# A change to a kernel

A Trainium2 kernel in raw Bass. Each change is traced through the code before it is run; then its result is given, and at the end why.

## The inputs

From the reference program:

~~~python
D_MODEL = 1024
BATCH = 1
SEQ = 1024
DEPTH = 2
DEC_BATCH = 8
DEC_SEQ = 4
PAST_LEN = 4096
PAGE_SIZE = 128
D_CONV_A = D_MODEL // 2
D_CONV_B = D_MODEL // 2
CONV_A_WIDTH = 31
CONV_B_WIDTH = 3
N_HEADS = 8
Q_LORA = 384
KV_LORA = 256
QK_NOPE = 128
QK_ROPE = 64
V_DIM = 128
ROPE_THETA = 10000.0
SM_SCALE = (QK_NOPE + QK_ROPE) ** -0.5
Q_BLOCK = 128
D_FF = -(-8 * D_MODEL // (3 * 256)) * 256
N_CONV_LAYERS = (DEPTH + 1) // 2
N_MLA_LAYERS = DEPTH // 2
RMS_EPS = 1e-6
LN_EPS = 1e-5
kernel_name = "hybrid_conformer_shortconv_mla_decoder_step"
~~~

The reference program's inputs, by name, type and shape:

~~~text
x_prompt: float32 [1, 1024, 1024]
x_sample: float32 [8, 4, 1024]
state_conv_a: float32 [1, 8, 30, 512]
state_conv_b: float32 [1, 8, 2, 512]
cache_kv_latent: float32 [1, 320, 128, 256]
cache_k_rope: float32 [1, 320, 128, 64]
page_table: int32 [8, 32]
mix_pre_gain: float32 [2, 1024]
mix_post_gain: float32 [2, 1024]
ffn_pre_gain: float32 [2, 1024]
ffn_post_gain: float32 [2, 1024]
w_ffn_gate: float32 [2, 1024, 2816]
w_ffn_up: float32 [2, 1024, 2816]
w_ffn_down: float32 [2, 2816, 1024]
w_in_conv: float32 [1, 1024, 2560]
conv_a_w: float32 [1, 31, 512]
conv_a_b: float32 [1, 512]
ln_a_gain: float32 [1, 512]
ln_a_bias: float32 [1, 512]
conv_b_w: float32 [1, 3, 512]
w_out_conv: float32 [1, 1024, 1024]
w_in_mla: float32 [1, 1024, 704]
q_norm_gain: float32 [1, 384]
w_uq: float32 [1, 384, 1536]
kv_norm_gain: float32 [1, 256]
w_uk: float32 [1, 256, 8, 128]
w_uv: float32 [1, 256, 8, 128]
w_o_mla: float32 [1, 1024, 1024]
~~~

## The kernel

This version passes the check below. Parts that the changes do not touch are left out, as marked.

~~~python
from contextlib import ExitStack
import numpy as np
import concourse.bass as bass
from concourse import mybir
F32 = mybir.dt.float32
F32R = mybir.dt.float32r
I32 = mybir.dt.int32
U32 = mybir.dt.uint32
ALU = mybir.AluOpType
ACT = mybir.ActivationFunctionType
AX_X = mybir.AxisListType.X
P = 128
SEQ, DEC_BATCH, DEC_SEQ = 1024, 8, 4
SAMPLE = DEC_BATCH * DEC_SEQ
TOKENS = SEQ + SAMPLE
GROUPS = 3
GW = TOKENS // GROUPS
D = 1024
DC = D // P
# ... lines 20 to 22 left out
CC = CHAN // P
TAPS_A, TAPS_B = 31, 3
PAD_A, PAD_B = TAPS_A - 1, TAPS_B - 1
HEADS = 8
Q_LORA, KV_LORA, ROPE, NOPE, VDIM = 384, 256, 64, 128, 128
QC, LC = Q_LORA // P, KV_LORA // P
QT = SEQ // P
PAGE, PAGES = 128, 32
RUN = 32
# ... lines 32 to 35 left out
ROW_MIX_PRE, ROW_MIX_POST, ROW_FFN_PRE, ROW_FFN_POST = 0, 16, 32, 48
# ... lines 37 to 39 left out
ROW_LN_B = ROW_LN_G + CC
ROW_QN = ROW_LN_B + CC
ROW_KVN = ROW_QN + QC
PARAM_ROWS = ROW_KVN + LC
TAP_ROWS = TAPS_A * CC
def group(t):
    return slice(t * GW, (t + 1) * GW)
# ... lines 47 to 60 left out
        mm = pe.matmul(out, w_lo(k), x_hi(k), start=False, stop=(k == chunks - 1))
# ... lines 62 to 64 left out
class Norm:
    SQUARES, ROWS = DC * GW, 2 * GW
    def __init__(self, nc, ctx, c, tag, rounds, space=None):
# ... lines 68 to 72 left out
        self.units = [(g, *rounds[r]) for g, r in order]
        sem = lambda n: nc.alloc_semaphore(f"{n}_{tag}")
        squares, rows = space or [ctx.enter_context(nc.sbuf_tensor(f"norm_{n}_{tag}", [P, size], F32))[:]
# ... lines 76 to 81 left out
        self.rstd_set, self.scaled = sem("rstd_set"), sem("scaled")
# ... lines 83 to 107 left out
    def act(self, act, weights=lambda: None):
        c, last = self.c, len(self.units) - 1
        def square(u, j):
# ... lines 111 to 114 left out
            g, _, src, _, _, _ = self.units[u]
            a, b = self.halves(u)[j]
            act.activation(self.squares[j][:, 0:b - a, :], src[:, a:b, group(g)], ACT.Square).then_inc(self.squared, 1)
        def split(u):
            g, kind, _, chunks, _, dst = self.units[u]
# ... lines 120 to 143 left out
    def pe(self, pe):
        for u, unit in enumerate(self.units):
            for j, (a, b) in enumerate(self.halves(u)):
                pe.wait_ge(self.squared, 2 * u + j + 1)
                if u and j == 0:
                    pe.wait_ge(self.root_set, u)
                for k in range(b - a):
                    mm = pe.matmul(self.total[:], self.c.ones[:], self.squares[j][:, k, :], start=(a + k == 0),
                                   stop=(a + k == unit[3] - 1))
                mm.then_inc(self.half_summed, 1)
    def dve(self, dve):
        c, last = self.c, len(self.units) - 1
        for u, (g, kind, src, chunks, col, dst) in enumerate(self.units):
# ... lines 157 to 177 left out
        for u, (g, kind, _, chunks, _, dst) in enumerate(self.units):
# ... lines 179 to 183 left out
        for u, (g, kind, _, chunks, _, dst) in enumerate(self.units):
# ... lines 185 to 189 left out
class LayerNorm:
    def __init__(self, nc, ctx, c, tag):
        self.c = c
        sb = lambda n, s: ctx.enter_context(nc.sbuf_tensor(f"ln_{n}", s, F32))
        sem = lambda n: nc.alloc_semaphore(f"ln_{n}")
# ... lines 195 to 198 left out
        self.root_set, self.rstd_set, self.scaled, self.silu_done = map(sem, ("root_set", "rstd_set", "scaled", "silu_done"))
# ... lines 200 to 203 left out
    def pe(self, pe):
        c = self.c
        def total(g):
            if g:
                pe.wait_ge(self.mean_set, g)
            for k in range(CC):
                mm = pe.matmul(self.total[:], c.ones[:], c.acc[:, k, group(g)], start=(k == 0), stop=(k == CC - 1))
            mm.then_inc(self.summed, 1)
        def total_squares(g):
            pe.wait_ge(self.squared, g + 1)
            if g:
                pe.wait_ge(self.root_set, g)
            for k in range(CC):
                mm = pe.matmul(self.total2[:], c.ones[:], self.squares[g % 2][:, k, :], start=(k == 0), stop=(k == CC - 1))
            mm.then_inc(self.summed2, 1)
        total(0)
        for g in range(GROUPS):
            if g + 1 < GROUPS:
                total(g + 1)
            total_squares(g)
# ... lines 224 to 282 left out
class Split:
# ... lines 284 to 286 left out
    def act(self, act, weights):
        weights()
        for g in range(GROUPS):
            act.copy(self.c.hi[:, :, group(g)], self.c.acc[:, :, group(g)]).then_inc(self.hi_set, 1)
    def wait_group(self, eng, g):
        eng.wait_ge(self.lo_set, g + 1)
    def pe(self, pe):
        pass
    def dve(self, dve):
        c = self.c
        for g in range(GROUPS):
            dve.wait_ge(self.hi_set, g + 1)
            dve.tensor_tensor(c.lo[:, :, group(g)], c.acc[:, :, group(g)], c.hi[:, :, group(g)].bitcast(F32),
                              ALU.subtract).then_inc(self.lo_set, 1)
# ... lines 301 to 305 left out
def load_stage(nc, c, t):
    with ExitStack() as ctx:
        sb = lambda n, s, d=F32: ctx.enter_context(nc.sbuf_tensor(n, s, d))
        sem = lambda n: nc.alloc_semaphore(n)
        rows = [sb(f"token_rows{j}", [P, D]) for j in range(2)]
# ... lines 311 to 315 left out
        bank = [ctx.enter_context(nc.psum_tensor(f"turn{j}", [P, 512], F32)) for j in range(4)]
# ... lines 317 to 319 left out
        turned, kept = sem("block_turned"), sem("block_kept")
        small_turned, small_kept = sem("small_turned"), sem("small_kept")
        block = ctx.enter_context(nc.Block())
# ... lines 323 to 341 left out
        def _(sp):
            sp.dma_start(c.ident[:], t["ident"]).then_inc(consts_landed, 16)
            def step(i, first):
                for j in range(2):
                    if not first:
                        sp.wait_ge(turned, 4 * i - 2 + 2 * j)
                    sp.dma_start(rows[j][:], x[2 * i + j]).then_inc(landed[j], 16)
            peeled(sp, QT // 2, step)
        @block.scalar
        def _(act):
# ... lines 352 to 366 left out
            def step(i, first):
                for j in range(2):
                    act.wait_ge(turned, 4 * i + 2 * j + 2)
                    act.copy(c.y[:, 4:8, bass.ts(2 * i + j, P)],
                             bank[2 * j + 1][:].rearrange("p (k n) -> p k n", k=4)).then_inc(kept, 1)
            peeled(act, QT // 2, step)
        @block.gpsimd
        def _(pool):
            pool.memset(c.ones[:], 1.0).then_inc(ones_set, 1)
            for j, eps in enumerate((RMS_EPS, LN_EPS)):
                pool.memset(c.eps[:, j:j + 1], eps).then_inc(ones_set, 1)
        @block.vector
        def _(dve):
            def step(i, first):
                for j in range(2):
                    dve.wait_ge(turned, 4 * i + 2 * j + 1)
                    dve.tensor_copy(c.y[:, 0:4, bass.ts(2 * i + j, P)],
                                    bank[2 * j][:].rearrange("p (k n) -> p k n", k=4)).then_inc(small_kept, 1)
            peeled(dve, QT // 2, step)
            for n, (dst, b, w, v) in enumerate(small_out):
                dve.wait_ge(small_turned, n + 1)
                dve.tensor_copy(dst, v(bank[b])).then_inc(small_kept, 1)
        @block.tensor
        def _(pe):
            pe.wait_ge(consts_landed, 16)
            def step(i, first):
                for j in range(2):
                    pe.wait_ge(landed[j], 16 * i + 16)
                    for half in range(2):
                        if not first:
                            if half == 0:
                                pe.wait_ge(small_kept, 2 * i + j - 1)
                            else:
                                pe.wait_ge(kept, 2 * i + j - 1)
                        for k in range(4):
                            mm = pe.transpose(bank[2 * j + half][:, k * P:(k + 1) * P],
                                              rows[j][:, (4 * half + k) * P:(4 * half + k + 1) * P], c.ident[:])
                        mm.then_inc(turned, 1)
            peeled(pe, QT // 2, step)
            pe.wait_ge(small_landed, 16 * 14)
            pe.wait_ge(kept, QT)
            for n, (b, pieces) in enumerate(small_in):
                pe.wait_ge(small_kept, QT + max(0, n - 1))
# ... lines 410 to 423 stand in the diff
        sem = lambda n: nc.alloc_semaphore(f"{n}_{tag}")
        sb = lambda n, d: [ctx.enter_context(nc.sbuf_tensor(f"{n}{j}_{tag}", [P, DC, P], d)) for j in range(2)]
        raw, w_hi, w_lo = sb("raw", F32), sb("w_hi", F32R), sb("w_lo", F32R)
        bank = [[ctx.enter_context(nc.psum_tensor(f"out{j}{g}_{tag}", [P, GW], F32)) for g in range(GROUPS)] for j in range(2)]
        norm = before(nc, ctx, c, tag) if before else norm and Norm(nc, ctx, c, tag, norm)
        landed = [sem(f"weights{j}_landed") for j in range(2)]
        hi_set = [sem(f"weights{j}_hi") for j in range(2)]
        lo_set = [sem(f"weights{j}_lo") for j in range(2)]
        done = [sem(f"product{j}_done") for j in range(2)]
        kept = [sem(f"product{j}_kept") for j in range(2)]
        block = ctx.enter_context(nc.Block())
        w_view = w.rearrange("(k p) n -> p k n", p=P)
        tail = [(j, x) for j, x in enumerate(widths[2 * pairs:])]
        def tiles(eng, one, around_first=lambda weights: weights()):
            def step(q, first):
                for j in range(2):
                    one(q, j, P, first)
            around_first(lambda: step(0, True))
            with eng.Fori(1, pairs) as q:
                step(q, False)
            for j, width in tail:
                one(pairs, j, width, False, twice and j == len(tail) - 1)
        @block.sync
        def _(sp):
            def load(q, j, width, first, double=False):
                if not first:
                    sp.wait_ge(lo_set[j], q)
                if double:
                    for i in range(2):
                        sp.dma_start(raw[j][:, :, i * ROPE:(i + 1) * ROPE], w_view[:, :, bass.ds((2 * q + j) * P, ROPE)]).then_inc(landed[j], 16)
                else:
                    sp.dma_start(raw[j][:, :, 0:width], w_view[:, :, bass.ds((2 * q + j) * P, width)]).then_inc(landed[j], 16)
            tiles(sp, load)
        @block.scalar
        def _(act):
            def round_hi(q, j, width, first, double=False):
                act.wait_ge(landed[j], 16 * q + (32 if double else 16))
                if not first:
                    act.wait_ge(done[j], 3 * q)
                act.copy(w_hi[j][:, :, 0:width], raw[j][:, :, 0:width]).then_inc(hi_set[j], 1)
            tiles(act, round_hi, lambda weights: norm.act(act, weights))
        @block.gpsimd
        def _(pool):
            def rest(q, j, width, first, double=False):
                pool.wait_ge(hi_set[j], q + 1)
                pool.tensor_tensor(w_lo[j][:, :, 0:width], raw[j][:, :, 0:width], w_hi[j][:, :, 0:width].bitcast(F32),
                                   ALU.subtract).then_inc(lo_set[j], 1)
            tiles(pool, rest, lambda weights: norm.pool(pool, weights))
        @block.tensor
        def _(pe):
            if norm:
                norm.pe(pe)
            def product(q, j, width, first, double=False):
                pe.wait_ge(lo_set[j], q + 1)
                for g in range(GROUPS):
                    if not first:
                        pe.wait_ge(kept[j], 3 * q - 2 + g)
                    elif norm and j == 0:
                        norm.wait_group(pe, g)
                    split_product(pe, bank[j][g][0:width, :], lambda k: w_hi[j][:, k, 0:width], lambda k: w_lo[j][:, k, 0:width],
                                  lambda k: c.hi[:, k, group(g)], lambda k: c.lo[:, k, group(g)], DC).then_inc(done[j], 1)
            tiles(pe, product)
        @block.vector
        def _(dve):
            if norm:
                norm.dve(dve)
                norm.wait_group(dve, GROUPS - 1)
            def keep(q, j, width, first, double=False):
                for g in range(GROUPS):
                    dve.wait_ge(done[j], 3 * q + g + 1)
                    dve.tensor_copy(dst[0:width, 2 * q + j, group(g)], bank[j][g][0:width, :]).then_inc(kept[j], 1)
            tiles(dve, keep)
def conv_stage(nc, c, t, mix):
    A_GATE, A_VAL, B_GATE, C_GATE, B_IN = range(5)
    column = {A_VAL: 0, A_GATE: 1, B_GATE: 2, C_GATE: 3, B_IN: 4}
    with ExitStack() as ctx:
        sb = lambda n, s, d=F32: ctx.enter_context(nc.sbuf_tensor(n, s, d))
        sem = lambda n: nc.alloc_semaphore(n)
        SLOT = (0, 1, 0, 1, 2)
        raw, w_hi, w_lo = ([sb(f"{n}{j}", [P, DC, P], d) for j in range(3)] for n, d in (("raw_in", F32), ("w_in_hi", F32R), ("w_in_lo", F32R)))
# ... lines 504 to 509 left out
        bank = [[ctx.enter_context(nc.psum_tensor(f"proj{j}{g}", [P, 512], F32)) for g in range(GROUPS)] for j in range(2)]
# ... lines 511 to 516 left out
        norm = Norm(nc, ctx, c, "mix0", [("pre", c.y, DC, ROW_MIX_PRE, c.acc)], space=(gates[:, 0:Norm.SQUARES], gates[:, Norm.SQUARES:Norm.SQUARES + Norm.ROWS]))
        turned, turned_kept, stored = sem("state_turned"), sem("state_kept"), sem("state_stored")
        block = ctx.enter_context(nc.Block())
# ... lines 520 to 527 left out
        def _(sp):
            def step(i, first):
                for s in range(5):
                    if s in (B_GATE, C_GATE):
                        sp.wait_ge(lo_set[s - 2], i + 1)
                    elif not first:
                        sp.wait_ge(lo_set[s + 2 if s < 2 else s], i)
                    sp.dma_start(raw[SLOT[s]][:], w_view[:, :, bass.ds(column[s] * CHAN + i * P, P)]).then_inc(landed[s], 16)
            for i in range(CC):
                step(i, i == 0)
            sp.wait_ge(turned_kept, len(pieces))
            new = {n: t[n].rearrange("l b w c -> (l b w) c") for n in t if n.startswith("new_conv")}
            for out, (_, _, rows) in zip((new["new_conv_a_prompt"], new["new_conv_a_sample"][0:SA // 2, :], new["new_conv_a_sample"][SA // 2:SA, :],
                                          new["new_conv_b_prompt"], new["new_conv_b_sample"]), pieces):
                sp.dma_start(out, rows).then_inc(stored, 16)
            sp.wait_ge(stored, 16 * len(pieces))
# ... lines 544 to 695 left out
def ffn_stage(nc, c, layer, t, norm):
    NB = DC * GROUPS
    PAIRS = FC // 2
    with ExitStack() as ctx:
        sb = lambda n, s, d=F32: ctx.enter_context(nc.sbuf_tensor(f"{n}{layer}", s, d))
        sem = lambda n: nc.alloc_semaphore(f"{n}{layer}")
        ps = lambda n, s: ctx.enter_context(nc.psum_tensor(f"{n}{layer}", s, F32))
        names = ("gate", "up")
        raw, w_hi, w_lo = ({n: sb(f"{what}_{n}", [P, DC, P], d)[:] for n in names}
# ... lines 705 to 709 left out
        norm = Norm(nc, ctx, c, f"ffn{layer}", norm, space=(down_space[:, 0:Norm.SQUARES], hidden[:, 0:Norm.ROWS]))
# ... lines 711 to 717 left out
        block = ctx.enter_context(nc.Block())
# ... lines 719 to 721 left out
        def _(sp):
            def load(name, f, first):
                if not first:
                    sp.wait_ge(lo_set[name], f)
                sp.dma_start(raw[name], view[name][:, :, bass.ds(f * P, P)]).then_inc(landed[name], 16)
            def step(q, first, last):
                load("gate", 2 * q + 1, False)
                load("up", 2 * q + 1, False)
                if first:
                    sp.wait_ge(norm.scaled, len(norm.units))
                else:
                    sp.wait_ge(lo_set["down"], q)
                sp.dma_start(down_space[:, 0:2 * D].rearrange("p (j n) -> p j n", j=2), down_view[q]).then_inc(landed["down"], 16)
                if not last:
                    load("gate", 2 * q + 2, False)
                    load("up", 2 * q + 2, False)
            load("gate", 0, True)
            load("up", 0, True)
            three_ends(sp, PAIRS, step)
        @block.tensor
        def _(pe):
            norm.pe(pe)
            def down(q):
                pe.wait_ge(lo_set["down"], q + 1)
                for m in range(DC):
                    for g in range(GROUPS):
# ... lines 748 to 751 left out
                        split_product(pe, down_bank[n % 2][:], lambda k: w_hi["down"][:, k, m, :], lambda k: w_lo["down"][:, k, m, :],
                                      lambda k: hid_hi[:, k, group(g)], lambda k: hid_lo[:, k, group(g)], 2).then_inc(down_done, 1)
            def half(f, first, name, bank, used, done):
                pe.wait_ge(lo_set[name], f + 1)
                for g in range(GROUPS):
                    if not first:
                        pe.wait_ge(used, 3 * f - 2 + g)
                    elif name == "gate":
                        norm.wait_group(pe, g)
                    split_product(pe, bank[g][:], lambda k: w_hi[name][:, k, :], lambda k: w_lo[name][:, k, :],
                                  lambda k: c.hi[:, k, group(g)], lambda k: c.lo[:, k, group(g)], DC).then_inc(done, 1)
# ... lines 763 to 772 left out
        def _(act):
            def round_hi(name, f, left=None, count=0):
# ... lines 775 to 777 left out
                act.copy(w_hi[name], raw[name]).then_inc(hi_set[name], 1)
            def step(q, first, last):
                for j in range(2):
                    f = 2 * q + j
                    for g in range(GROUPS):
# ... lines 783 to 785 left out
                        act.activation(hidden[:, group(g)], gate_bank[g][:], ACT.Silu).then_inc(silu_done, 1)
                    if not (last and j):
                        round_hi("gate", f + 1, gate_done, 3 * f + 3)
                    for g in range(GROUPS):
                        act.wait_ge(hidden_set, 3 * f + g + 1)
                        act.copy(hid_hi[:, j, group(g)], hidden[:, group(g)]).then_inc(hid_hi_set, 1)
# ... lines 792 to 798 left out
        def _(pool):
            def rest(name, f):
                pool.wait_ge(hi_set[name], f + 1)
                pool.tensor_tensor(w_lo[name], raw[name], w_hi[name].bitcast(F32), ALU.subtract).then_inc(lo_set[name], 1)
            def step(q, first, last):
                rest("gate", 2 * q + 1)
                rest("up", 2 * q + 1)
                rest("down", q)
                if not last:
                    rest("gate", 2 * q + 2)
                    rest("up", 2 * q + 2)
            norm.pool(pool, lambda: [rest(name, 0) for name in names])
            three_ends(pool, PAIRS, step)
        @block.vector
        def _(dve):
            norm.dve(dve)
            norm.wait_group(dve, GROUPS - 1)
            for j in range(2):
                dve.memset(c.acc[:, j * DC // 2:(j + 1) * DC // 2, :], 0.0).then_inc(down_free, 1)
            def add(q):
                dve.wait_ge(down_free, NB * q + 2)
                for m in range(DC):
                    for g in range(GROUPS):
                        n = m * GROUPS + g
                        dve.wait_ge(down_done, NB * q + n + 1)
                        dve.tensor_tensor(c.acc[:, m, group(g)], c.acc[:, m, group(g)], down_bank[n % 2][:],
                                          ALU.add).then_inc(down_free, 1)
            def step(q, first):
                if not first:
                    add(q - 1)
                for j in range(2):
                    f = 2 * q + j
                    for g in range(GROUPS):
                        dve.wait_ge(up_done, 3 * f + g + 1)
                        dve.wait_ge(silu_done, 3 * f + g + 1)
                        dve.tensor_tensor(hidden[:, group(g)], up_bank[g][:], hidden[:, group(g)], ALU.mult).then_inc(hidden_set, 1)
                    for g in range(GROUPS):
                        dve.wait_ge(hid_hi_set, 3 * f + g + 1)
                        dve.tensor_tensor(hid_lo[:, j, group(g)], hidden[:, group(g)], hid_hi[:, j, group(g)].bitcast(F32),
                                          ALU.subtract).then_inc(hid_lo_set, 1)
            peeled(dve, PAIRS, step)
            add(PAIRS - 1)
def latent_stage(nc, c, t, k):
# ... lines 842 to 905 stand in the diff
ORDER = ("S0 M0 E0 S1 M1 E1 N0 F0 F1 S2 M2 T0 N1 E2 F2 S3 M3 T1 N2 E3 F3 S4 M4 T2 N3 E4 F4 S5 M5 T3 N4 E5 P0 O0 "
         "F5 S6 M6 T4 N5 E6 F6 S7 M7 T5 N6 E7 F7 T6 N7 A0 F8 T7 P1 O1").split()
PREPARE = [("QN0", "QN1"), ("QN2", "QR0"), ("KN0", "QR1"), ("KN1", "QR2"), ("SW0", "V0"), ("SW1", "V1"), ("SW2", "UK"), (), ("LAT",)]
def banks_of(i):
    return [list(range(a, min(a + 4, i + 1))) for a in range(0, i + 1, 4)]
def prepare_items(f, pair_first):
    return [x for x in PREPARE[f] if pair_first or x[:2] not in ("QR", "SW")]
def attention_stage(nc, c, t, k, cq):
    with ExitStack() as ctx:
        sb = lambda n, s, d=F32: ctx.enter_context(nc.sbuf_tensor(n, s, d))
        sem = lambda n: nc.alloc_semaphore(n)
        ps = lambda n, s: ctx.enter_context(nc.psum_tensor(n, s, F32))
        two = lambda n, s: [sb(f"{n}{j}", s) for j in range(2)]
        w_qn, w_uk, w_uv = two("w_q_nope", [P, QC, NOPE]), two("w_uk", [P, LC, NOPE]), two("w_uv", [P, LC, VDIM])
        w_qr, w_ukT = sb("w_q_rope", [P, QC, 2, ROPE]), sb("w_uk_turned", [P, LC, P])
        q_nope, q_rope, q_raw, by_sin = [c.acc[:, QC + j, :] for j in range(2)], c.acc[:, QC + 2, :], c.acc[:, QC + 3, :], c.acc[:, QC + 4, :]
        k_nope, v_rows = two("k_nope", [P, SEQ]), two("v_rows", [P, QT, VDIM])
        prob = two("prob", [P, SEQ])
        probT = [sb(f"prob_turned{i}", [P, 4 * (i + 1), 512]) for i in range(2)]
        top, bias, total, inv = (sb(n, [P, QT]) for n in ("row_max", "row_bias", "row_total", "row_inverse"))
        score = [ps(f"score{j}", [P, SEQ]) for j in range(2)]
# ... lines 927 to 929 left out
        misc_done, kept = sem("misc_done"), {"act": sem("misc_kept_act"), "dve": sem("misc_kept_dve")}
# ... lines 931 to 934 left out
        block = ctx.enter_context(nc.Block())
# ... lines 936 to 948 left out
        class Use:
# ... lines 950 to 960 left out
            def wait_free(self, pe):
                n = self.n - 2
                if n >= 0 or self.p is not None:
                    who = keeper((self.uses if n >= 0 else PAIR)[n][1])
                    pe.wait_ge(kept[who], self.kept_with(n, who))
            def wait_kept(self, eng):
                eng.wait_ge(kept[self.keeper], self.kept_with(self.n, self.keeper))
# ... lines 968 to 975 left out
        def _(sp):
            def load_head(h):
                j = h % 2
                if h >= 2:
                    sp.wait_ge(misc_done, prepared_in(h // 2 - 1, j, h == 2, "LAT").done)
                at = h * (NOPE + ROPE)
                sp.dma_start(w_qn[j][:], w_uq[:, :, at:at + NOPE]).then_inc(w_landed[j], 16)
                sp.dma_start(w_uk[j][:], uk_view[:, :, h * NOPE:(h + 1) * NOPE]).then_inc(w_landed[j], 16)
                sp.dma_start(w_uv[j][:], uv_view[:, :, h * VDIM:(h + 1) * VDIM]).then_inc(w_landed[j], 16)
                if j == 0:
                    for i in range(2):
                        at = (h + i) * (NOPE + ROPE) + NOPE
                        sp.dma_start(w_qr[:, :, i, :], w_uq[:, :, at:at + ROPE]).then_inc(w_qr_landed, 16)
            for h in range(HEADS):
                load_head(h)
# ... lines 991 to 1069 left out
        def _(act):
            def item(p, j, name, n, s, first):
# ... lines 1072 to 1078 left out
                if name[:2] in ("QN", "QR"):
                    dst, src = (q_nope[s] if name[1] == "N" else q_raw)[:, group(g)], b[:, 0:GW]
                elif name[:2] == "KN":
                    dst, src = k_nope[s][:, g * 512:(g + 1) * 512], b[:]
                elif name[0] == "V":
                    dst, src = v_rows[s][:, 4 * g:4 * g + 4, :], b[:].rearrange("p (k n) -> p k n", k=4)
                elif name == "UK":
                    dst, src = w_ukT[:], b[:, 0:LC * P].rearrange("p (l n) -> p l n", l=LC)
                else:
                    dst = c.q_lat_s[:, :, bass.ds(2 * n + s, 1), :].rearrange("p l h n -> p l (h n)")
                    src = b[:, 0:LC * SAMPLE].rearrange("p (l n) -> p l n", l=LC)
# ... lines 1090 to 1111 left out
        def _(dve):
# ... lines 1113 to 1119 left out
            def add(n):
# ... lines 1121 to 1125 left out
            def pair(p, first, last):
                for j in range(2):
                    base = 2 * QT * p + QT * j
                    for what in ORDER:
                        i = int(what[1])
                        n = base + i + 1
                        if what[0] == "M":
                            dve.wait_ge(scored, n)
                            own = slice(i * P, (i + 1) * P)
# ... lines 1135 to 1160 left out
def sample_stage(nc, c, t):
    PER = 4
    PAIRS = RUN // (2 * PER)
    ROWS = HEADS * DEC_SEQ
    HALF = PER * P
    KEYS = 2 * HALF
    with ExitStack() as ctx:
        sb = lambda n, s, d=F32: ctx.enter_context(nc.sbuf_tensor(n, s, d))
        sem = lambda n: nc.alloc_semaphore(n)
# ... lines 1170 to 1174 left out
        latent = [sb(f"cache_latent{j}", [P, RUN * KV_LORA]) for j in range(2)]
# ... lines 1176 to 1181 left out
        inv, out_rows = sb("s_inverse", [ROWS, 1]), sb("s_out_rows", [ROWS, KV_LORA])
        flat = c.acc[:].rearrange("p a n -> p (a n)")
        at = iter(range(0, DC * TOKENS, ROWS))
# ... lines 1185 to 1194 left out
        consts, crossed, ids_set = sem("s_consts"), sem("q_rope_crossed"), sem("ids_set")
        landed = [[sem(f"latent{j}_first_landed"), sem(f"latent{j}_second_landed"), sem(f"rope{j}_landed")] for j in range(2)]
        half_left = sem("latent_first_left")
        zeroed, q_half_set, q_set, new_empty = sem("s_zeroed"), sem("q_rope_half_set"), sem("s_q_set"), sem("s_new_empty")
        turned = sem("s_turned")
        kept = {"act": sem("s_turned_kept_act"), "dve": sem("s_turned_kept_dve")}
# ... lines 1201 to 1204 left out
        block = ctx.enter_context(nc.Block())
# ... lines 1206 to 1214 left out
        LISTS = {0: FIRST, 1: USES, 2: USES, "after": EARLIER + OUT}
        assert USES[-4:] == FIRST[-4:] and len(FIRST) % 4 == 0 and len(USES) % 4 == 0
        class Use:
            def __init__(self, b, before, key):
                uses = LISTS[before]
# ... lines 1220 to 1240 left out
        def _(sp):
            sp.dma_start(pages[:], t["pages"]).then_inc(consts, 16)
            sp.dma_start(offset[:], t["run_offset"]).then_inc(consts, 16)
            sp.dma_start(new_mask[:], t["new_mask"]).then_inc(consts, 16)
            sp.dma_start(own_query[:], t["own_query"]).then_inc(consts, 16)
            sp.wait_ge(zeroed, 1)
            for j in range(2):
                sp.dma_start(rope_both[(1 - j) * ROPE:(2 - j) * ROPE, 1 - j, j::2, :], c.q_rope_s[j * ROPE:(j + 1) * ROPE]).then_inc(crossed, 16)
        @block.gpsimd
        def _(pool):
            pool.wait_ge(ids_set, 3)
            half = RUN // 2 * KV_LORA
            for b in range(DEC_BATCH):
                j = b % 2
                places = ((rope[j][:], cache_r, 2, scored, PAIRS * (b - 1)), (latent[j][:, 0:half], cache_l, 0, half_left, b - 1),
                          (latent[j][:, half:2 * half], cache_l, 1, batch_done, b - 1))
                for dst, src, n, left, count in places:
                    if b >= 2:
                        pool.wait_ge(left, count)
                    pool.indirect_dma_start(dst, None, src, bass.IndirectOffsetOnAxis(ap=ids[:, n, b:b + 1], axis=0)
                                            ).then_inc(landed[j][n], 16)
        @block.tensor
        def _(pe):
            def turn_keys(b, j, m, before):
                for (_, _, what), _ in keys_uses(m):
                    use = Use(b, before, ("keys", m, what))
                    use.wait_free(pe)
                    for i in range(PER):
                        row = 2 * PER * m + 2 * i
                        if what == "rope":
                            src = rope[j][:, row * ROPE:(row + 2) * ROPE]
                        else:
                            odd, l = what
                            src = latent[j][:, (row + odd) * KV_LORA + l * P:(row + odd) * KV_LORA + (l + 1) * P]
# ... lines 1275 to 1388 left out
        def _(dve):
# ... lines 1390 to 1424 left out
            def set_queries(b, j, before):
                if before == 2:
                    dve.wait_ge(scored, PAIRS * b - PAIRS)
                at = bass.ds(b * DEC_SEQ, DEC_SEQ)
# ... lines 1429 to 1451 left out
            for n, per_page in enumerate((2 * RUNS_PER_PAGE, 2 * RUNS_PER_PAGE, RUNS_PER_PAGE)):
                dve.tensor_scalar(ids[:, n, :], pages[:], float(per_page), offset[:, n:n + 1], ALU.mult, ALU.add).then_inc(ids_set, 1)
            dve.wait_ge(zeroed, 1)
            for j in range(2):
                dve.tensor_copy(rope_both[j * ROPE:(j + 1) * ROPE, j, j::2, :], c.q_rope_s[j * ROPE:(j + 1) * ROPE]).then_inc(q_half_set, 1)
            dve.memset(scores[:, KEYS:KEYS + SAMPLE], NEG).then_inc(new_empty, 1)
# ... lines 1458 to 1466 left out
def sample_value_stage(nc, c, t):
    with ExitStack() as ctx:
        sem = lambda n: nc.alloc_semaphore(n)
        w_uv = ctx.enter_context(nc.sbuf_tensor("w_uv_all", [P, LC, HEADS * VDIM], F32))
        bank = ctx.enter_context(nc.psum_tensor("value_bank", [P, HEADS, SAMPLE], F32))
        landed, done, kept = sem("w_uv_all_landed"), sem("values_done"), sem("values_kept")
        block = ctx.enter_context(nc.Block())
        @block.sync
        def _(sp):
            sp.dma_start(w_uv[:], t["w_uv"].rearrange("l (k p) h n -> p (l k) (h n)", p=P)).then_inc(landed, 16)
        @block.tensor
        def _(pe):
            pe.wait_ge(landed, 16)
            for h in range(HEADS):
                for l in range(LC):
                    mm = pe.matmul(bank[:, h, :], w_uv[:, l, h * VDIM:(h + 1) * VDIM], c.o_lat_s[:, l, h, :],
                                   start=(l == 0), stop=(l == LC - 1))
            mm.then_inc(done, 1)
        HALF = DC // 2
        @block.scalar
        def _(act):
            act.copy(c.acc[:, 0:HALF, 0:SEQ], c.value[:, 0:HALF, :]).then_inc(kept, 1)
        @block.vector
        def _(dve):
            dve.tensor_copy(c.acc[:, HALF:DC, 0:SEQ], c.value[:, HALF:DC, :]).then_inc(kept, 1)
            dve.wait_ge(done, 1)
            dve.tensor_copy(c.acc[:, :, SEQ:TOKENS], bank[:]).then_inc(kept, 1)
def store_stage(nc, c, t):
    SLOTS = 4
    with ExitStack() as ctx:
        sem = lambda n: nc.alloc_semaphore(n)
        rows = ctx.enter_context(nc.sbuf_tensor("out_rows", [P, SLOTS, D], F32))
        bank = [ctx.enter_context(nc.psum_tensor(f"out_bank{j}", [P, 512], F32)) for j in range(4)]
        turned, kept = sem("out_turned"), [sem(f"out_kept{j}") for j in range(2)]
        stored = [sem(f"out_stored{j}") for j in range(SLOTS)]
        norm = Norm(nc, ctx, c, "out", [("post", c.acc, DC, ROW_FFN_POST + DC, c.acc)])
        block = ctx.enter_context(nc.Block())
# ... lines 1504 to 1506 left out
        def _(pe):
            norm.pe(pe)
            for i, width in tiles:
                norm.wait_group(pe, (i * P + width - 1) // GW)
                for half in range(2):
                    if i >= 2:
                        pe.wait_ge(kept[half], i - 1)
                    for n in range(4):
                        mm = pe.transpose(bank[2 * (i % 2) + half][0:width, n * P:(n + 1) * P],
                                          c.y[:, 4 * half + n, i * P:i * P + width], c.ident[:])
                    mm.then_inc(turned, 1)
        def keep(eng, copy, half):
            for i, width in tiles:
                eng.wait_ge(turned, 2 * i + half + 1)
                if i >= SLOTS:
                    eng.wait_ge(stored[i % SLOTS], 16 * (i // SLOTS))
                copy(rows[0:width, i % SLOTS, half * 512:(half + 1) * 512],
                     bank[2 * (i % 2) + half][0:width, :]).then_inc(kept[half], 1)
        @block.scalar
        def _(act):
            norm.act(act)
            keep(act, act.copy, 0)
        @block.vector
        def _(dve):
            norm.dve(dve)
            keep(dve, dve.tensor_copy, 1)
        @block.gpsimd
        def _(pool):
            norm.pool(pool)
        @block.sync
        def _(sp):
            for i, width in tiles:
                for half in range(2):
                    sp.wait_ge(kept[half], i + 1)
                out = y[i] if i < QT else t["y_sample"].rearrange("b s d -> (b s) d")
                sp.dma_start(out, rows[0:width, i % SLOTS, :]).then_inc(stored[i % SLOTS], 16)
            for j in range(SLOTS):
                sp.wait_ge(stored[j], 16 * len(range(j, QT + 1, SLOTS)))
def operand_buffers(nc, ctx, c, tag):
    c.hi, c.lo = (ctx.enter_context(nc.sbuf_tensor(f"operand_{n}{tag}", [P, DC, TOKENS], F32R)) for n in ("hi", "lo"))
def trunk(nc, t):
    c = Chip()
    start = nc.snapshot_sems()
    with ExitStack() as ctx:
        sb = lambda n, s, d=F32: ctx.enter_context(nc.sbuf_tensor(n, s, d))
        c.ident, c.ones, c.eps = sb("ident_sb", [P, P]), sb("ones_sb", [P, P]), sb("rms_and_layer_eps", [P, 2])
        c.param = sb("params", [P, PARAM_ROWS + TAP_ROWS])
        c.y, c.acc = (sb(n, [P, DC, TOKENS]) for n in ("residual", "summed"))
        SA = DEC_BATCH * PAD_A
        with ExitStack() as layer0:
            operand_buffers(nc, layer0, c, "0")
            with ExitStack() as conv:
                csb = lambda n, s, d=F32: conv.enter_context(nc.sbuf_tensor(n, s, d))
                c.state = csb("states", [P, CC, SA + DEC_BATCH * PAD_B])
                c.tails = csb("state_tails", [P, CC, PAD_A + SA + PAD_B + DEC_BATCH * PAD_B])
                load_stage(nc, c, t)
                conv_stage(nc, c, t, c.acc)
                project_stage(nc, c, "w_out", t["w_out_conv"][0], [P] * DC, c.acc, before=LayerNorm)
            reuse_semaphores(nc, start)
            ffn_stage(nc, c, 0, t, sandwich(c, ROW_MIX_POST, ROW_FFN_PRE))
            project_stage(nc, c, "w_mla", t["w_in_mla"][0], [P] * 6, c.acc, sandwich(c, ROW_FFN_POST, ROW_MIX_PRE + DC), twice=True)
        with ExitStack() as mla:
            msb = lambda n, s, d=F32: mla.enter_context(nc.sbuf_tensor(n, s, d))
            c.value = msb("values", [P, DC, SEQ])
            c.new_latent, c.new_key, c.new_rows = msb("new_latent", [P, LC, SAMPLE]), msb("new_key", [P, SAMPLE]), msb("new_rows", [SAMPLE, KV_LORA])
            c.q_lat_s, c.q_rope_s = msb("q_lat_sample", [P, LC, HEADS, SAMPLE]), msb("q_rope_sample", [P, HEADS // 2, SAMPLE])
            c.o_lat_s = msb("o_lat_sample", [P, LC, HEADS, SAMPLE])
            with ExitStack() as prompt:
                psb = lambda n, s, d=F32: prompt.enter_context(nc.sbuf_tensor(n, s, d))
                k = Chip()
# ... lines 1577 to 1584 stand in the diff
            sample_stage(nc, c, t)
            sample_value_stage(nc, c, t)
        with ExitStack() as layer1:
            operand_buffers(nc, layer1, c, "1")
            project_stage(nc, c, "w_o", t["w_o_mla"][0], [P] * DC, c.acc, before=Split)
            reuse_semaphores(nc, start)
            ffn_stage(nc, c, 1, t, sandwich(c, ROW_MIX_POST + DC, ROW_FFN_PRE + DC))
        store_stage(nc, c, t)
_OUTS = [("y_prompt", (1, SEQ, D)), ("y_sample", (DEC_BATCH, DEC_SEQ, D)),
         ("new_conv_a_prompt", (1, 1, PAD_A, CHAN)), ("new_conv_a_sample", (1, DEC_BATCH, PAD_A, CHAN)),
         ("new_conv_b_prompt", (1, 1, PAD_B, CHAN)), ("new_conv_b_sample", (1, DEC_BATCH, PAD_B, CHAN)),
         ("new_kv_latent_prompt", (1, 1, SEQ, KV_LORA)), ("new_kv_latent_sample", (1, DEC_BATCH, DEC_SEQ, KV_LORA)),
         ("new_k_rope_prompt", (1, 1, SEQ, ROPE)), ("new_k_rope_sample", (1, DEC_BATCH, DEC_SEQ, ROPE))]
def _constants():
    f = np.float32
    half = ROPE // 2
    inv_freq = (f(1.0) / (f(10000.0) ** (np.arange(half, dtype=f) * f(2.0 / ROPE)))).astype(f)
    pos = np.concatenate([np.arange(SEQ), np.tile(PAGES * PAGE + np.arange(DEC_SEQ), DEC_BATCH)]).astype(f)
    ang = (inv_freq[:, None] * pos[None, :]).astype(f)
    swap = np.zeros((ROPE, ROPE), f)
    for r in range(half):
        swap[half + r, r] = -1.0
        swap[r, half + r] = 1.0
    q = np.arange(P)
    row_step = np.arange(HEADS * DEC_SEQ) % DEC_SEQ
    key_batch, key_step = np.arange(SAMPLE) // DEC_SEQ, np.arange(SAMPLE) % DEC_SEQ
    ok = (key_batch[None, None, :] == np.arange(DEC_BATCH)[None, :, None]) & (key_step[None, None, :] <= row_step[:, None, None])
    own = np.tile(np.eye(HEADS * DEC_SEQ, dtype=f), (P // (HEADS * DEC_SEQ), 1))
    return {
        "ident": np.eye(P, dtype=f),
        "rope_cos": np.ascontiguousarray(np.tile(np.cos(ang), (4, 1))),
        "rope_sin": np.ascontiguousarray(np.tile(np.sin(ang), (4, 1))),
        "rope_swap": np.kron(np.eye(2, dtype=f), swap),
# ... lines 1618 to 1638 left out
~~~

## The check

Each version is built for the chip and then run in the instruction-level simulator with its race detector on. The run must end, and the outputs must be finite and agree with the reference within bounds. A version can fail by a data race, a semaphore race, a deadlock, NaN or inf, wrong values, a read of memory that it has not written, or a refusal by the build. The simulator fills memory that was never written with NaN and refuses most reads of bytes that still belong to an earlier tile.

## Change 1, to the kernel above

~~~diff
--- before.py
+++ after.py
@@ -410,14 +410,6 @@
                 for src, k_rows, at, width in pieces:
                     mm = pe.transpose(bank[b][:, at:at + width], src, c.ident[0:k_rows, 0:k_rows])
                 mm.then_inc(small_turned, 1)
-def norm_stage(nc, c, tag, rounds):
-    with ExitStack() as ctx:
-        norm = Norm(nc, ctx, c, tag, rounds)
-        block = ctx.enter_context(nc.Block())
-        block.scalar(norm.act)
-        block.tensor(norm.pe)
-        block.vector(norm.dve)
-        block.gpsimd(norm.pool)
 def project_stage(nc, c, tag, w, widths, dst, norm=None, before=None, twice=False):
     pairs = (len(widths) - twice) // 2
     with ExitStack() as ctx:
@@ -842,64 +834,86 @@
     with ExitStack() as ctx:
         sb = lambda n, s, d=F32: ctx.enter_context(nc.sbuf_tensor(n, s, d))
         sem = lambda n: nc.alloc_semaphore(n)
-        by_cos, by_sin = sb("key_by_cos", [P, GROUPS, GW]), sb("key_by_sin", [P, GROUPS, GW])
+        by_cos, by_sin = sb("key_by_cos", [P, TOKENS]), sb("key_by_sin", [P, TOKENS])
         key_rows, latent_rows = sb("key_rows", [P, QT + 1, ROPE]), sb("latent_rows", [P, QT + 1, KV_LORA])
         rot = [ctx.enter_context(nc.psum_tensor(f"key_rotated{g}", [P, GW], F32)) for g in range(GROUPS)]
         bank = [ctx.enter_context(nc.psum_tensor(f"latent_turn{j}", [P, 512], F32)) for j in range(2)]
-        consts, rotated, parts, key_set = sem("rope_consts"), sem("key_turned"), sem("key_parts"), sem("key_set")
+        norm = Norm(nc, ctx, c, "lat", [("plain", c.acc, QC, ROW_QN, c.acc), ("plain", c.acc[:, QC:QC + LC, :], LC, ROW_KVN, k.latent)])
+        consts, rotated, key_set = sem("rope_consts"), sem("key_turned"), sem("key_set")
+        cos_set, sin_set = sem("key_by_cos_set"), sem("key_by_sin_set")
         turned, kept, stored = sem("latent_turned"), sem("latent_kept"), sem("latent_stored")
         copied, zeroed = sem("sample_keys_copied"), sem("rows_zeroed")
         block = ctx.enter_context(nc.Block())
         raw = c.acc[:, QC + LC, :]
+        uses = []
+        for i in range(0, QT, 2):
+            uses.append(([(k.latent[:, l, (i + j) * P:(i + j + 1) * P], P, (LC * j + l) * P) for j in range(2) for l in range(LC)],
+                         P, 2 * KV_LORA, latent_rows[:, i:i + 2, :].rearrange("p a d -> p (a d)")))
+        uses.append(([(k.latent[:, l, SEQ:TOKENS], P, l * P) for l in range(LC)], SAMPLE, KV_LORA, latent_rows[0:SAMPLE, QT, :]))
+        LATENT_USES = len(uses)
+        uses.append(([(k.key[0][0:ROPE, i * P:(i + 1) * P], ROPE, i * ROPE) for i in range(QT)], P, QT * ROPE,
+                     key_rows[:, 0:QT, :].rearrange("p a d -> p (a d)")))
+        uses.append(([(k.key[0][0:ROPE, SEQ:TOKENS], ROPE, 0)], SAMPLE, ROPE, key_rows[0:SAMPLE, QT, :]))
         @block.scalar
         def _(act):
+            act.dma_start(k.swap[:], t["rope_swap"]).then_inc(consts, 16)
             act.dma_start(k.cos[:], t["rope_cos"]).then_inc(consts, 16)
             act.dma_start(k.sin[:], t["rope_sin"]).then_inc(consts, 16)
-            act.dma_start(k.swap[:], t["rope_swap"]).then_inc(consts, 16)
             act.dma_start(k.causal[:], t["causal"]).then_inc(consts, 16)
+            norm.act(act)
+            for n, (_, rows, columns, dst) in enumerate(uses):
+                act.wait_ge(turned, n + 1)
+                act.copy(dst, bank[n % 2][0:rows, 0:columns]).then_inc(kept, 1)
         @block.tensor
         def _(pe):
+            norm.pe(pe)
             pe.wait_ge(consts, 64)
             for g in range(GROUPS):
                 pe.matmul(rot[g][:], k.swap[:], raw[:, group(g)], start=True, stop=True).then_inc(rotated, 1)
-            pe.wait_ge(key_set, 2 * GROUPS)
-            for i in range(QT + 1):
-                if i >= 2:
-                    pe.wait_ge(kept, 2 * i - 2)
-                width = P if i < QT else SAMPLE
-                cols = slice(i * P, i * P + width)
-                for l in range(LC):
-                    pe.transpose(bank[i % 2][0:width, l * P:(l + 1) * P], k.latent[:, l, cols], c.ident[:])
-                pe.transpose(bank[i % 2][0:width, KV_LORA:KV_LORA + ROPE], k.key[0][0:ROPE, cols],
-                             c.ident[0:ROPE, 0:ROPE]).then_inc(turned, 1)
+            for n, (sources, out_rows, _, _) in enumerate(uses):
+                if n == 0:
+                    pe.wait_ge(norm.scaled, len(norm.units))
+                if n == LATENT_USES:
+                    pe.wait_ge(key_set, 2)
+                if n >= 2:
+                    pe.wait_ge(kept, n - 1)
+                for src, rows, at in sources:
+                    mm = pe.transpose(bank[n % 2][0:out_rows, at:at + rows], src, c.ident[0:rows, 0:rows])
+                mm.then_inc(turned, 1)
         @block.vector
         def _(dve):
-            dve.memset(k.key[0][ROPE:P, :], 0.0).then_inc(zeroed, 1)
-            dve.memset(k.key[1][0:ROPE, :], 0.0).then_inc(zeroed, 1)
+            norm.dve(dve)
             dve.wait_ge(consts, 64)
             for g in range(GROUPS):
-                dve.tensor_tensor(by_cos[:, g, :], raw[:, group(g)], k.cos[:, group(g)], ALU.mult).then_inc(parts, 1)
                 dve.wait_ge(rotated, g + 1)
-                dve.tensor_tensor(by_sin[:, g, :], rot[g][:], k.sin[:, group(g)], ALU.mult).then_inc(parts, 1)
-            for g in range(GROUPS):
-                dve.wait_ge(parts, 2 * GROUPS)
-                for j in range(2):
-                    own = slice(j * ROPE, (j + 1) * ROPE)
-                    dve.tensor_tensor(k.key[j][own, group(g)], by_cos[own, g, :], by_sin[own, g, :], ALU.add).then_inc(key_set, 1)
-            for i in range(QT + 1):
-                dve.wait_ge(turned, i + 1)
-                width = P if i < QT else SAMPLE
-                dve.tensor_copy(latent_rows[0:width, i, :], bank[i % 2][0:width, 0:KV_LORA]).then_inc(kept, 1)
-                dve.tensor_copy(key_rows[0:width, i, :], bank[i % 2][0:width, KV_LORA:KV_LORA + ROPE]).then_inc(kept, 1)
-            dve.wait_ge(kept, 2 * QT + 2)
-            dve.tensor_copy(c.new_latent[:], k.latent[:, :, SEQ:TOKENS]).then_inc(copied, 1)
-            dve.tensor_copy(c.new_key[:], k.key[0][:, SEQ:TOKENS]).then_inc(copied, 1)
-            dve.tensor_copy(c.new_rows[:], latent_rows[0:SAMPLE, QT, :]).then_inc(copied, 1)
+                dve.tensor_tensor(by_sin[:, group(g)], rot[g][:], k.sin[:, group(g)], ALU.mult).then_inc(sin_set, 1)
+            dve.wait_ge(sin_set, GROUPS)
+            dve.wait_ge(cos_set, 1)
+            for j in range(2):
+                own = slice(j * ROPE, (j + 1) * ROPE)
+                dve.tensor_tensor(k.key[j][own, :], by_cos[own, :], by_sin[own, :], ALU.add).then_inc(key_set, 1)
+        @block.gpsimd
+        def _(pool):
+            pool.memset(k.key[0][ROPE:P, :], 0.0).then_inc(zeroed, 1)
+            pool.memset(k.key[1][0:ROPE, :], 0.0).then_inc(zeroed, 1)
+            pool.wait_ge(zeroed, 2)
+            pool.wait_ge(consts, 64)
+            pool.tensor_tensor(by_cos[:], raw, k.cos[:], ALU.mult).then_inc(cos_set, 1)
+            pool.wait_ge(cos_set, 1)
+            pool.wait_ge(norm.scaled, len(norm.units))
+            pool.tensor_copy(c.new_latent[:], k.latent[:, :, SEQ:TOKENS]).then_inc(copied, 1)
+            pool.wait_ge(key_set, 2)
+            pool.wait_ge(copied, 1)
+            pool.tensor_copy(c.new_key[:], k.key[0][:, SEQ:TOKENS]).then_inc(copied, 1)
+            pool.wait_ge(kept, LATENT_USES)
+            pool.wait_ge(copied, 2)
+            pool.tensor_copy(c.new_rows[:], latent_rows[0:SAMPLE, QT, :]).then_inc(copied, 1)
         @block.sync
         def _(sp):
-            sp.wait_ge(kept, 2 * QT + 2)
+            sp.wait_ge(kept, LATENT_USES)
             sp.dma_start(t["new_kv_latent_prompt"].rearrange("l b (n p) d -> p (l b n) d", p=P), latent_rows[:, 0:QT, :]).then_inc(stored, 16)
             sp.dma_start(t["new_kv_latent_sample"].rearrange("l b s d -> (l b s) d"), latent_rows[0:SAMPLE, QT, :]).then_inc(stored, 16)
+            sp.wait_ge(kept, len(uses))
             sp.dma_start(t["new_k_rope_prompt"].rearrange("l b (n p) d -> p (l b n) d", p=P), key_rows[:, 0:QT, :]).then_inc(stored, 16)
             sp.dma_start(t["new_k_rope_sample"].rearrange("l b s d -> (l b s) d"), key_rows[0:SAMPLE, QT, :]).then_inc(stored, 16)
             sp.wait_ge(stored, 64)
@@ -1577,8 +1591,6 @@
                 k.latent, k.key = psb("latent", [P, LC, TOKENS]), [psb(f"key{j}", [P, TOKENS]) for j in range(2)]
                 k.cos, k.sin = psb("cos_sb", [P, TOKENS]), psb("sin_sb", [P, TOKENS])
                 k.swap, k.causal = psb("swap_sb", [P, P]), psb("causal_sb", [P, P])
-                ckv = c.acc[:, QC:QC + LC, :]
-                norm_stage(nc, c, "lat", [("plain", c.acc, QC, ROW_QN, c.acc), ("plain", ckv, LC, ROW_KVN, k.latent)])
                 reuse_semaphores(nc, start)
                 latent_stage(nc, c, t, k)
                 attention_stage(nc, c, t, k, c.acc)
~~~

### Trace

1. Hunks in order.
- `norm_stage` is removed: its own Block, with `norm.act`, `norm.pe`, `norm.dve`, `norm.pool`.
- `latent_stage` setup: `by_cos`/`by_sin` go from [P, 3, 352] to [P, 1056]. A `Norm` tagged "lat" is built here. `parts` is replaced by `cos_set` and `sin_set`. A list `uses` is added.
- Scalar: const DMAs reordered, `norm.act`, then PSUM copies. Tensor: `norm.pe`, three rotations, seven transpose uses.
- Vector: `norm.dve`, `by_sin`, key sums. Gpsimd (new): memsets, `by_cos`, three copies. Sync: stores split into two waits.
- `trunk`: the `norm_stage` call goes; `reuse_semaphores` now precedes the norm.

2. Shapes of `uses`. `range(0, 8, 2)` gives four prompt pairs. For i=0 the sources land at (2*j+l)*128 = 0, 128, 256, 384, so 512 fp32 columns fill one 2 KiB bank. The destination `latent_rows[:, 0:2, :]` flattens to 512 with a (row block) outside d, and d = l*128 + column, so the order agrees. The fifth use turns two [128, 32] pieces into [32, 256]. `LATENT_USES` is 5. The sixth turns eight [64, 128] pieces into [128, 64] at i*64, 512 columns. The seventh gives [32, 64]. In `at:at + rows`, rows is the source partition count: 128 for latents, 64 for keys, which is the output width. Identity slices are 128x128 and 64x64. All shapes match.

3. PSUM use: three `rot`, two `bank`, plus Norm. `project_stage` holds six GW outputs together with a Norm, so Norm takes at most two of eight banks; here the total is at most seven.

4. Bank turnover between PE and ScalarE. Use 0 writes bank 0 and use 1 writes bank 1 with no `kept` wait, both fresh. Use 2 waits `kept >= 1`, after copy 0 has emptied bank 0. Use 4 waits 3, covering copy 2. Use 6 waits 5, covering copy 4. The copy for use n waits `turned >= n + 1`, set by the last transpose; the Trainium skill's TensorE page says matmuls complete in program order, so earlier transposes have landed. PE and ScalarE never meet in one bank. Vector reads `rot[g]` only after `rotated >= g + 1`, while PE writes another tensor.

5. Does the dropped `norm.pool` leave anything undone? Old code ran it for kind "plain"; the new gpsimd body never calls it. Its body is left out. What is printed: the Vector loop unpacks `src, chunks, col, dst`, all that scaling needs. The two later printed loops unpack `(g, kind, _, chunks, _, dst)`, with neither source nor parameter column, so neither can apply the norm's weight from those names. A kind-dependent step on dst, such as a hi/lo remainder for projected operands, would fit. No printed line makes a plain unit depend on Pool. The new waits name only `norm.scaled`. This stays a residual risk, not a finding.

6. Is `norm.scaled >= len(norm.units)` the right count? Two rounds by three groups give 6 units. `ffn_stage` uses the identical wait before overwriting the squares space, over a two-round norm, which shows one increment per unit there. The line for "plain" is left out; nothing printed exempts it. PE (at n = 0) and Pool (before `new_latent`) both take this wait ahead of reading `k.latent`.

7. Deadlock trace. ScalarE issues four DMAs, runs `norm.act`, then waits `turned`. PE runs `norm.pe`, waits `consts` 64, rotates, then waits `scaled`. Vector finishes `norm.dve`, needing only ScalarE and PE norm work on what is printed, and then waits `rotated`. Pool reaches `cos_set` without depending on later work. Vector sets `key_set` to 2, PE proceeds to use 5 and ScalarE copies it. Pool's `kept >= 5` needs only the latent uses. No cycle is visible.

8. Memory order for the rope key. Constants: one semaphore, four DMAs of 16, and every reader waits 64, the full sum, so partial landings cannot satisfy it. `raw` is chunk 5 of `c.acc`; the norm writes chunks 0-2 and `k.latent`, and reads 3-4, so Pool and PE may read chunk 5 at any time. `by_cos` is written whole by Pool and `cos_set` is waited on by Vector. `by_sin` groups count to 3 before the sums, which closes the same-engine read after write. Each sum has both SBUF inputs starting at partition 0 or both at 64, so no quadrant mismatch arises.

9. Keys: `key[0]` partitions 64-127 and `key[1]` 0-63 are Pool memsets; Vector writes the other halves, so writes are disjoint. `new_key` copies all of `key[0]`'s sample columns after `zeroed >= 2` and `key_set >= 2`. PE reads only rows 0-63 after `key_set` 2. Pool touches SBUF alone, as required; `by_sin` with its PSUM operand remains on Vector, one PSUM input only.

10. `new_rows` reads `latent_rows[0:32, QT, :]` after `kept >= 5`, the fifth copy. Sync stores latents after 5, keys after 7, and waits `stored` 64. `kept` is now raised by ScalarE alone, `cos_set`, `zeroed` and `copied` by Pool alone, `sin_set` and `key_set` by Vector alone. The `copied` waits at 1 and 2 precede the next increments. No two queues compete for one count.

11. The lost Block boundary: old order was norm, end of Block, clear, latent. The order now relied on is `scaled` for latents, while normalised queries in `c.acc` are read only in `attention_stage`, after this Block. `reuse_semaphores` directly after `project_stage` parallels the call after the earlier projection. The semaphore segment gains one Norm's set.

12. Norm adds 11,264 bytes of squares plus 2,816 of rows. The large live tensors are y and acc 67,584, values 32,768, latent 8,448, keys 8,448, cos and sin 8,448. With the stage's 19,968 the total remains well below 208 KiB.

13. Forecast: no printed line yields a fault. The riskiest new access is PE's read of `k.latent` in the norm's own Block, closed by `pe.wait_ge(norm.scaled, len(norm.units))`. The uncalled `norm.pool` is the remaining doubt, since its body is left out. A pass is expected.

Verdict before the run: it passes the check (chance of passing: 83 in 100).

### Result

The version passed the check.

## Why change 1 passed

A near version failed with a data race:

~~~text
RaceCondition: Serialization hazard (Pool instruction with Q7 core 0 writing SBUF partitions 64-79 then Pool instruction with Q7 core 4 writing SBUF partitions 64-79): the earlier instruction is Pool instruction #142 and engine Pool is only synchronized with Pool instructions through #141 when the current instruction issues; two Q7 cores both reading, or both writing, the same 16 SBUF partitions at the same time can corrupt data and hang the Pool engine (seen on trn2 hardware). Make the Pool engine wait for the earlier instruction's completion before it issues the current one.
Earlier instruction:
[cut]
~~~

From that version to this one:

~~~diff
--- before.py
+++ after.py
@@ -897,12 +897,15 @@
             pool.memset(k.key[0][ROPE:P, :], 0.0).then_inc(zeroed, 1)
             pool.memset(k.key[1][0:ROPE, :], 0.0).then_inc(zeroed, 1)
+            pool.wait_ge(zeroed, 2)
             pool.wait_ge(consts, 64)
             pool.tensor_tensor(by_cos[:], raw, k.cos[:], ALU.mult).then_inc(cos_set, 1)
+            pool.wait_ge(cos_set, 1)
             pool.wait_ge(norm.scaled, len(norm.units))
             pool.tensor_copy(c.new_latent[:], k.latent[:, :, SEQ:TOKENS]).then_inc(copied, 1)
             pool.wait_ge(key_set, 2)
-            pool.wait_ge(zeroed, 2)
+            pool.wait_ge(copied, 1)
             pool.tensor_copy(c.new_key[:], k.key[0][:, SEQ:TOKENS]).then_inc(copied, 1)
             pool.wait_ge(kept, LATENT_USES)
+            pool.wait_ge(copied, 2)
             pool.tensor_copy(c.new_rows[:], latent_rows[0:SAMPLE, QT, :]).then_inc(copied, 1)
         @block.sync
~~~

The change moves the key memsets and `by_cos` to Pool, and the weakest place is the step from the memsets to that product. `k.key[0][ROPE:P, :]` starts at partition 64, and Pool's cores are counted from an operand's start, so core 0 writes partitions 64-79. `by_cos[:]` starts at partition 0, so there core 4 writes partitions 64-79. Pool instructions in program order are not a barrier between cores, and two cores must not both write the same 16 partitions at once.

`pool.wait_ge(zeroed, 2)` now stands before `pool.tensor_tensor(by_cos[:], ...)`. Both memsets raise `zeroed` on completion, so `by_cos` issues only after them.

The near version had that wait below the `new_latent` copy; only `consts` stood before `by_cos`, and it covers DMAs alone. Its message names core 0 then core 4 writing 64-79, with the earlier instruction #142 not yet waited for. The pair is likely the `k.key[0]` memset and `by_cos`; the cut message does not name it. The second memset starts at partition 0 and covers 64 partitions, so it has no core on 64-79.

The rule on the hazard comes from the message. The Trainium skill's GPSIMD page states that consecutive Pool instructions are no barrier between cores, and asks for a wait where one reads what another core wrote. The added `cos_set` and `copied` waits separate operands that all start at partition 0; dropping them is not run.

On a chip. No chip run of this version is shown, and a pass in the simulator leaves that open.

The trace in hindsight. The forecast was right. Step 9 came nearest: it cited `zeroed >= 2`, but for `new_key`, and treated only "disjoint" halves shared with Vector. No step asked whether the memset starting at partition 64 and `by_cos` starting at 0 put different Pool cores on partitions 64-79, so the deciding wait was passed over. Steps 5, 6 and 11 rested on left-out Norm and attention lines; the pass settles, in the simulator, that the uncalled `norm.pool` and the `norm.scaled` count do no harm here. Step 3 inferred the Norm's bank count, and the build accepted it.

To carry over. When work moves to Pool and consecutive Pool instructions have operands starting at different partitions, map cores from each start and look for a completion wait wherever two cores fall on the same 16 partitions.
